# A change to a kernel

A Trainium2 kernel in raw Bass. Each change is traced through the code before it is run; then its result is given, and at the end why.

## The inputs

From the reference program:

~~~python
D_MODEL = 1024
BATCH = 1
SEQ = 1024
DEPTH = 2
DEC_BATCH = 8
DEC_SEQ = 4
PAST_LEN = 256
PAGE_SIZE = 128
N_MIXERS = 2
N_CONV_LAYERS = (DEPTH + 1) // 2
N_ATTN_LAYERS = DEPTH // 2
N_HEADS = 16
HEAD_DIM = D_MODEL // N_HEADS
CONV_WIDTH = 3
D_FF = 2816
Q_BLOCK = 128
NORM_EPS = 1e-6
SB_BIAS_MEAN = -6.0
kernel_name = "hybrid_shortconv_stickbreaking_convffn_step"
_drawn_inputs = setup_inputs
def setup_inputs(seed: int = 0) -> dict:
    key = jax.random.key(seed)
    ks = jax.random.split(key, 24)
    n_pages = PAST_LEN // PAGE_SIZE
    n_used = DEC_BATCH * n_pages
    n_pool = (5 * n_used + 3) // 4
    nrm = jax.random.normal
    f32 = jnp.float32
    d, w = D_MODEL, CONV_WIDTH
    perm = jax.random.permutation(ks[0], n_pool)[:n_used]
    page_table = perm.reshape(DEC_BATCH, n_pages).astype(jnp.int32)
    return {
        "x_prompt": nrm(ks[1], (BATCH, SEQ, d), f32),
        "x_sample": nrm(ks[2], (DEC_BATCH, DEC_SEQ, d), f32),
        "cache_k": nrm(ks[3], (N_ATTN_LAYERS, n_pool, PAGE_SIZE, N_HEADS, HEAD_DIM), f32),
        "cache_v": nrm(ks[4], (N_ATTN_LAYERS, n_pool, PAGE_SIZE, N_HEADS, HEAD_DIM), f32),
        "state_conv": nrm(ks[5], (N_CONV_LAYERS, DEC_BATCH, w - 1, d), f32),
        "state_ffn": nrm(ks[6], (DEPTH, DEC_BATCH, w - 1, D_FF), f32),
        "page_table": page_table,
        "norm_mix": 1.0 + 0.02 * nrm(ks[7], (DEPTH, d), f32),
        "norm_ffn": 1.0 + 0.02 * nrm(ks[8], (DEPTH, d), f32),
        "norm_final": 1.0 + 0.02 * nrm(ks[9], (d,), f32),
        "w_sc_in": nrm(ks[10], (N_CONV_LAYERS, d, 3 * d), f32) * d ** -0.5,
        "w_sc_dw": nrm(ks[11], (N_CONV_LAYERS, w, d), f32) * w ** -0.5,
        "w_sc_out": nrm(ks[12], (N_CONV_LAYERS, d, d), f32) * d ** -0.5,
        "w_qkv": nrm(ks[13], (N_ATTN_LAYERS, d, 3 * d), f32) * d ** -0.5,
        "w_o": nrm(ks[14], (N_ATTN_LAYERS, d, d), f32) * d ** -0.5,
        "sb_bias": SB_BIAS_MEAN + 0.5 * nrm(ks[19], (N_ATTN_LAYERS, N_HEADS), f32),
        "w_ffn_up": nrm(ks[15], (DEPTH, d, 2 * D_FF), f32) * d ** -0.5,
        "w_ffn_dw": nrm(ks[16], (DEPTH, w, D_FF), f32) * w ** -0.5,
        "b_ffn_dw": 0.01 * nrm(ks[17], (DEPTH, D_FF), f32),
        "w_ffn_down": nrm(ks[18], (DEPTH, D_FF, d), f32) * D_FF ** -0.5,
    }
def setup_inputs(seed=0):
    import zlib
    import numpy as np
    out = dict(_drawn_inputs(seed))
    spreads = {}
    factors = {'norm_final': 8.123,
     'sb_bias': 29.728,
     'b_ffn_dw': 8.0,
     'cache_k': 8.0,
     'cache_v': 8.0,
     'w_o': 8.0}
    for name, (base, spread) in spreads.items():
        noise = np.random.default_rng([zlib.crc32(name.encode()), seed]).standard_normal(out[name].shape)
        drawn = base * np.exp(spread * noise) if base else spread * noise
        out[name] = __import__('jax').numpy.asarray(drawn.astype(out[name].dtype))
    for name, factor in factors.items():
        out[name] = (out[name] * factor).astype(out[name].dtype)
    return out
~~~

## The kernel

This version passes the check below. Parts that the changes do not touch are left out, as marked.

~~~python
import concourse.bass as bass
from concourse import mybir
from contextlib import ExitStack
P = 128
D = 1024
KC = D // P
SEQ = 1024
NB, NT = 8, 4
NS = NB * NT
T = SEQ + NS
TJ = 3
TW = T // TJ
# ... lines 13 to 15 left out
H, DH = 16, 64
PAGES, PG = 2, 128
PAST = PAGES * PG
# ... lines 19 to 28 left out
RAW, SPLIT = 2, 3
# ... lines 30 to 63 left out
RING, QUAD_BANK, MEAN_BANK = 6, 6, 7
FIRST_BANK = [0, 1, 2, 3, 4, 5, 0, 1, 2]
# ... lines 66 to 70 left out
QT = SEQ // P
STEPS = QT
TILE = [QT - 1 - s for s in range(STEPS)]
WIDTH = [P * (i + 1) for i in TILE]
WIDE = [i >= 4 for i in TILE]
N_WIDE = sum(WIDE)
CHUNKS = 3 * TJ
PER_HEAD = 2 * STEPS
PER_TURN = 2 * (STEPS + N_WIDE)
PER_SECOND = 2 * N_WIDE
PER_VALUES = STEPS + N_WIDE
TURN_0, VALUES_0, FIRST_0, OUT_0 = 4, 5, 1, 1
# ... lines 83 to 94 left out
def pair_count(pair, more=None):
    if more is None:
        return lambda per, n: pair * per + n
    return lambda per, n: pair * (2 * per) + (more * per + n)
Y_BY_DVE = (0, 4, 8)
Y_BY_POOL = [KC - n for n in Y_BY_DVE]
def build(nc, x_in, weights, taps_sc, taps_ffn, state_sc, state_ffn, gains, bias_heads, bias_rows,
# ... lines 102 to 105 left out
    ds = bass.ds
    ctx = ExitStack()
    with ctx:
# ... lines 109 to 112 left out
        top = [base]
        def at(offset, name, shape, dt):
            return nc.alloc_sbuf_tensor_at(name, shape, dt, offset=offset)
        def size(shape, dt):
            n = 1
            for d in shape[1:]:
                n *= d
            return -(-n * (2 if dt == bf16 else 4) // 32) * 32
        def sb(name, shape, dt=f32):
            t = at(top[0], name, shape, dt)
            top[0] += size(shape, dt)
            assert top[0] <= base + arena, name
            return t
        x = sb("x", [P, KC, T])
        h_at = top[0]
        h_hi = sb("h_hi", [P, KC, T], f32r)
        h_lo = sb("h_lo", [P, KC, T], f32r)
        h_end = top[0]
# ... lines 131 to 134 left out
        ident = sb("ident", [P, P])
        ident_b = sb("ident_b", [P, P], bf16)
        diag_b = sb("diag_b", [P, P], bf16)
        new_b = sb("new_b", [P, NB // 2, NS], bf16)
# ... lines 139 to 145 left out
        bias_r = sb("bias_r", [P, 2])
# ... lines 147 to 150 left out
        page_row = sb("page_row", [1, NB * PAGES], i32)
        rstd = sb("rstd", [P, T])
        overlay = top[0]
        mixed = sb("mixed", [P, KC, T])
        after_mixed = top[0]
        ext = [sb(f"ext{n}", [P, T + CW - 1]) for n in range(2)]
        smp = [sb(f"smp{n}", [P, NB, CW - 1 + NT]) for n in range(2)]
        y = [sb(f"y{n}", [P, T]) for n in range(2)]
        square = [sb(f"square{n}", [P, T]) for n in range(2)]
        total = sb("total", [P, T])
        c_gate = [sb(f"c_gate{n}", [P, T]) for n in range(2)]
        new_ffn = sb("new_ffn", [P, FC, (1 + NB) * (CW - 1)])
        rstd2 = total
        quad = sb("quad", [P, TW])
        top[0] = overlay
        a_hi = sb("a_hi", [P, 2, 2, T], f32r)
        a_lo = sb("a_lo", [P, 2, 2, T], f32r)
        assert top[0] == after_mixed
        q_s = sb("q_s", [P, KC, NS])
# ... lines 170 to 179 stand in the diff
        w_second = [sb(f"w_second{h}", [P, 4, P]) for h in range(2)]
        top[0] = base
        beta = [[sb(f"beta{n}{h}", [P, SEQ]) for h in range(2)] for n in range(2)]
        keep = [sb(f"keep{h}", [P, SEQ]) for h in range(2)]
# ... lines 184 to 199 stand in the diff
        x_spill = nc.dram_tensor("x_spill", (KC, P, T), f32, kind="Internal").ap()
        bank = [ctx.enter_context(nc.psum_tensor(f"bank{n}", [P, 3 if n < 2 else 2, 512], f32)) for n in range(3)]
        out = [bank[0], bank[1]]
        spare = bank[2]
        def result(s):
            return out[s][:, :, 0:TW]
        score = [out[1][:, 0:2, :].rearrange("p a b -> p (a b)"), spare[:, :, :].rearrange("p a b -> p (a b)")]
        def prompt_block(n):
            return slice(n % TJ * TW, min((n % TJ + 1) * TW, SEQ))
        def wide(t):
            return t.rearrange("p (a b) -> p a b", a=TJ)
        def projected(n):
            return bank[n // 3][:, n % 3, 0:TW]
        def tokens(j):
# ... lines 214 to 221 stand in the diff
        def sem(name):
            return ctx.enter_context(nc.semaphore(name))
        raw_loaded = [sem(f"raw_loaded{n}") for n in range(RAW)]
        w_high = sem("w_high")
        w_split = sem("w_split")
# ... lines 227 to 235 left out
        s_o_rows = sem("s_o_rows")
        s_o_turned = sem("s_o_turned")
# ... lines 238 to 249 left out
        made = sem("made")
        x_spilled = sem("x_spilled")
        x_back = sem("x_back")
        lin_full = sem("lin_full")
        lin_taken = sem("lin_taken")
        q_copied = sem("q_copied")
        k_copied = sem("k_copied")
        qk_high = sem("qk_high")
        qk_ready = sem("qk_ready")
        v_copied = sem("v_copied")
        k_stored = sem("k_stored")
        v_stored = sem("v_stored")
        att_out = sem("att_out")
# ... lines 263 to 281 left out
        keep_done = sem("keep_done")
# ... lines 283 to 287 left out
        pv_done = sem("pv_done")
        page_k_in = [sem(f"page_k_in{n}") for n in range(4)]
        page_v_in = [sem(f"page_v_in{n}") for n in range(4)]
        page_ids = sem("page_ids")
        s_set = sem("s_set")
        s_scored = sem("s_scored")
        s_beta = sem("s_beta")
        s_keep = sem("s_keep")
        s_scan = sem("s_scan")
        s_weighed = sem("s_weighed")
        s_turned = sem("s_turned")
        s_wt = sem("s_wt")
        s_full = sem("s_full")
        s_vturned = sem("s_vturned")
        s_vnew = sem("s_vnew")
        s_out = sem("s_out")
# ... lines 304 to 308 left out
            if Y_BY_DVE[j]:
                engine.wait_ge(y_made, sum(Y_BY_DVE[:j + 1]))
        @block.sync
        def _(sp):
            def load_tile(n, slot):
# ... lines 314 to 321 stand in the diff
            for j in range(1, TJ):
                for g in range(2):
                    rows = slice(g * KC // 2, (g + 1) * KC // 2)
                    sp.dma_start(x[:, rows, tokens(j)],
                                 x_in[rows, :, tokens(j)].rearrange("f p t -> p f t")).then_inc(x_rest[j - 1][g], 16)
                if j == 1:
                    load_tile(1, 1)
            sp.dma_start(tap_sc[:, :, :], taps_sc).then_inc(consts, 16)
            sp.dma_start(st_sc[:, :, :, :], state_sc).then_inc(state_loaded, 16)
            sp.dma_start(page_row[:, :], pages).then_inc(page_ids, 16)
            sp.dma_start(tap_ffn[:, :, :], taps_ffn).then_inc(consts, 16)
            sp.dma_start(ident[:, :], ident_in).then_inc(consts, 16)
            sp.dma_start(ident_b[:, :], ident_b_in).then_inc(consts, 16)
            sp.dma_start(diag_b[:, :], mask_diag).then_inc(consts, 16)
            for n in range(2, UNROLL):
                load_tile(n, n % RAW)
            sp.dma_start(new_b[:, :, :], mask_new).then_inc(consts, 16)
            sp.dma_start(bias_h[:, 0, :], bias_heads).then_inc(consts, 16)
            sp.dma_start(bias_r[:, 0:1], bias_rows).then_inc(consts, 16)
            sp.dma_start(st_ffn[:, :, :, :], state_ffn).then_inc(state_loaded, 16)
            early = T_WO + SPLIT + 1
            assert early % UNROLL == 0
            with sp.Fori(1, early // UNROLL) as i:
# ... lines 345 to 367 stand in the diff
                    load_tile(i * UNROLL + (early + u), u % RAW)
            for n in range(rest - rest % UNROLL, rest):
                load_tile(early + n, n % RAW)
            for j in range(TJ):
                y_ready(sp, j)
                sp.dma_start(y_out[KC // 2:KC, :, tokens(j)].rearrange("f p t -> p f t"),
                             y_rows[:, KC // 2:KC, tokens(j)]).then_inc(stored, 16)
        @block.gpsimd
        def _(pool):
            def split_tile(n, slot, ring, nth):
                pool.wait_ge(raw_loaded[slot], nth * 16)
                pool.wait_ge(w_used, n + 1)
                pool.sem_inc(split_begun, 1)
# ... lines 381 to 384 left out
            pool.sem_inc(w_used, SPLIT - 1)
# ... lines 386 to 390 left out
            for j in range(TJ - 1):
                pool.wait_ge(rstd_made, TJ * 4 + j + 1)
                for f in range(Y_BY_DVE[j], KC):
                    pool.wait_ge(y_gained, sum(Y_BY_POOL[:j]) + f - Y_BY_DVE[j] + 1)
                    nc.gpsimd.tensor_tensor(y_rows[:, f, tokens(j)], y_rows[:, f, tokens(j)], rstd[:, tokens(j)],
                                            ALU.mult).then_inc(y_by_pool, 1)
        @block.tensor
        def _(pe):
            def three(o, w, c0, hi, lo, first, last, counts=False):
                mm = nc.tensor.matmul(o, w_hi[w][:, c0:c0 + P], hi, start=first, stop=False)
# ... lines 401 to 413 left out
            def linear(tile, ring, s, fill, midway=None):
                pe.wait_ge(w_split, tile + (RAW + 1))
                pe.wait_ge(taken[s], fill + 1)
                for k in range(KC):
                    for j in range(TJ):
                        mm = three(out[s][:, j, 0:TW], ring, k * P, h_hi[:, k, tokens(j)],
# ... lines 420 to 423 left out
            def first_linear(tile, s, fill, h_base):
                pe.wait_ge(w_split, tile + (RAW + 1))
                pe.wait_ge(taken[s], fill + 1)
                for j in range(TJ):
                    for k in range(KC):
                        pe.wait_ge(h_ready, h_base + j * KC + k + 1)
                        mm = three(out[s][:, j, 0:TW], tile % SPLIT, k * P, h_hi[:, k, tokens(j)],
                                   h_lo[:, k, tokens(j)], k == 0, k == KC - 1, k == j == 0)
                mm.then_inc(full[s], 1)
            def last_linear(tile, s, fill):
                pe.wait_ge(w_split, tile + (RAW + 1))
                pe.wait_ge(taken[s], fill + 1)
                for j in range(TJ):
                    for k in range(KC):
                        mm = three(out[s][:, j, 0:TW], tile % SPLIT, k * P, h_hi[:, k, tokens(j)],
# ... lines 439 to 541 left out
            def scores(count, s, par):
                i, width = TILE[s], WIDTH[s]
                pe.wait_ge(keep_done, count(PER_HEAD, 2 * s + 2))
                parts = ((q_hi, k_hi), (q_hi, k_lo), (q_lo, k_hi))
                for n0 in range(0, width, 512):
                    n1 = min(n0 + 512, width)
                    for part, (q, k) in enumerate(parts):
                        for h in range(2):
                            rows = slice(DH * h, DH * h + DH)
                            nc.tensor.matmul(score[h][:, n0:n1], q[par][rows, i * P:(i + 1) * P], k[par][rows, n0:n1],
                                             start=part == 0, stop=part == 2 and n1 < width)
                for h in range(2):
                    nc.tensor.matmul(score[h][:, width - P:width], ident_b[:, :], diag_b[:, :],
                                     start=False, stop=True).then_inc(scored, 1)
            def project(count, n, bank_n, half=None, h_base=None):
                w, j = n // TJ, n % TJ
                ring = (T_QKV + w) % SPLIT
                for k in range(KC) if half is None else range(half * KC // 2, (half + 1) * KC // 2):
# ... lines 560 to 563 left out
                    mm = three(projected(bank_n), ring, k * P, h_hi[:, k, j * TW:(j + 1) * TW],
                               h_lo[:, k, j * TW:(j + 1) * TW], k == 0, k == KC - 1, j == k == 0)
                    if k == KC - 1:
                        mm.then_inc(lin_full, 1)
            def turn(count, s, u):
                for h in range(2):
                    if u == 0:
                        pe.wait_ge(weighed, count(PER_HEAD, 2 * s + h + 2))
                    if u == 1:
                        pe.wait_ge(first_copied, count(PER_HEAD, 2 * s + h + 1 + FIRST_0))
                    elif s == 0:
                        pe.wait_ge(v_ready, count(2, 2))
                    elif WIDE[s - 1]:
                        pe.wait_ge(second_copied, count(PER_SECOND, second_done(s - 1) - 1 + h))
                    else:
                        pe.wait_ge(first_copied, count(PER_HEAD, 2 * (s - 1) + h + 1 + FIRST_0))
                    for b in blocks(s, u):
                        mm = nc.tensor.transpose(turned[h][:, (b - 4 * u) * P:(b - 4 * u + 1) * P],
                                                 beta[s % 2][h][:, b * P:(b + 1) * P], ident[:, :])
                    mm.then_inc(turn_done, 1)
            def turn_v(count):
                pe.wait_ge(lin_taken, count(CHUNKS, CHUNKS))
                pe.wait_ge(first_copied, count(PER_HEAD, FIRST_0))
                for b in range(QT):
# ... lines 588 to 597 stand in the diff
                        pe.wait_ge(att_out, count(2, 1 + OUT_0))
                else:
                    pe.wait_ge(second_copied, count(PER_SECOND, second_done(s)))
                w = (w_first, w_second)[u]
                for b in blocks(s, u):
                    for h in range(2):
                        cols = slice(DH * h, DH * h + DH)
                        mm = nc.tensor.matmul(attended[cols, i % 4 * P:(i % 4 + 1) * P], v_rows[:, b, cols],
                                              w[h][:, b - 4 * u, :], start=b == 0, stop=b == i)
                mm.then_inc(pv_done, 1)
            def attend(count, after, par):
                for s in range(STEPS):
                    if s + 1 < STEPS:
                        scores(count, s + 1, par)
                    elif after is not None:
                        pe.wait_ge(qk_ready, after(2 * TJ, 2 * TJ))
                        scores(after, 0, 1 - par)
# ... lines 615 to 618 left out
                    if after is not None:
                        pe.wait_ge(lin_taken, after(CHUNKS, s))
# ... lines 621 to 624 left out
                    if after is not None:
                        if s == STEPS - 1:
                            pe.wait_ge(lin_taken, after(CHUNKS, STEPS))
# ... lines 628 to 630 left out
                    values(count, s, 0)
                    if WIDE[s]:
                        turn(count, s, 1)
            first = pair_count(0)
            for n in range(CHUNKS):
                if n < RING:
                    pe.wait_ge(block_taken, TAKEN_FFN0 + BLOCKS - RING + n + 1)
                else:
                    pe.wait_ge(lin_taken, n - RING + 1)
# ... lines 640 to 643 left out
                if n == 1:
                    fold_mean(2, 2)
                if n == 2 * TJ:
                    pe.wait_ge(qk_ready, 2 * TJ)
# ... lines 648 to 722 stand in the diff
            fold_mean(4, 2)
        @block.scalar
        def _(act):
            def act_op(o, i, func=ACT.Copy, **kw):
                return nc.scalar.activation(o, i, func, **kw)
# ... lines 728 to 730 left out
            act.sem_inc(convolved, 2)
            def high(nth, f, j):
                act_op(h_hi[:, f, tokens(j)], x[:, f, tokens(j)], scale=gain[:, nth, f:f + 1]).then_inc(h_high, 1)
            def square_block(nth, f, j, nth_square):
                if nth_square >= 2:
                    act.wait_ge(summed, SUM_BASE[nth] + nth_square - 1)
                act_op(square[f % 2][:, tokens(j)], x[:, f, tokens(j)], ACT.Square).then_inc(squared, 1)
            def square_in_ring(nth, c):
                if c >= SQUARE_RING:
                    act.wait_ge(quads, QUADS * (nth // 4) + (c - SQUARE_RING) // 4 + 1)
                act_op(square_of(c), x[:, c % KC, tokens(c // KC)], ACT.Square).then_inc(squared, 1)
            def copy_sums(nth, j):
# ... lines 743 to 745 left out
                act_op(quad[:, :], projected(QUAD_BANK)).then_inc(quad_copied, 1)
            def root(nth, j, n):
                act.wait_ge(mean_full, TJ * nth + j + 1)
                act_op(total[:, tokens(j)], projected(n), ACT.Sqrt, bias=eps[:, 0:1]).then_inc(root_made, 1)
# ... lines 750 to 814 left out
            def split_mixed(ready):
                for j in range(TJ):
                    for f in range(KC):
                        ready(f, j)
                        act_op(h_hi[:, f, tokens(j)], mixed[:, f, tokens(j)]).then_inc(h_high, 1)
# ... lines 820 to 904 left out
            def store_v(count):
                act.wait_ge(lin_taken, count(CHUNKS, CHUNKS))
                act.dma_start(v_out[ds(count(1, 0), 1), :, :].rearrange("o p t -> p (o t)"),
                              v_t[:, :]).then_inc(v_stored, 16)
                new_tokens(count, v_s, v_t, v_copied)
            def sigmoids(count, s, par):
                for h in range(2):
                    width = WIDTH[s]
                    act.wait_ge(scored, count(PER_HEAD, 2 * s + h + 1))
                    before = s - 2
                    act.wait_ge(turn_done, count(PER_TURN, turns(before, int(WIDE[before]), h) + TURN_0))
                    act_op(beta[s % 2][h][:, 0:width], score[h][:, 0:width], ACT.Sigmoid,
                           bias=bias_pair[par][:, 0, h:h + 1]).then_inc(beta_done, 1)
                    act.wait_ge(scanned, count(PER_HEAD, 2 * s + h + 1))
                    act_op(keep[h][:, 0:width], score[h][:, 0:width], ACT.Sigmoid, scale=-1.0,
                           bias=bias_pair[par][:, 1, h:h + 1]).then_inc(keep_done, 1)
            def copy_first(count, s):
                n = len(blocks(s, 0))
                act.wait_ge(pv_done, count(PER_VALUES, values_done(s - 1, 0) + VALUES_0))
                for h in range(2):
                    act.wait_ge(turn_done, count(PER_TURN, turns(s, 0, h) + TURN_0))
                    act_op(w_first[h][:, 0:n, :].rearrange("p a b -> p (a b)"),
                           turned[h][:, 0:n * P]).then_inc(first_copied, 1)
            def take_attended(count, s, u, half):
                act.wait_ge(pv_done, count(PER_VALUES, values_done(s, u) + VALUES_0))
                act_op(mixed[:, ds(count(1, 0), 1), 512 * half:512 * half + 512].rearrange("p o t -> p (o t)"),
                       attended).then_inc(att_out, 1)
            def attend(count, after, par):
                for s in range(STEPS):
# ... lines 934 to 946 left out
                    if s == 4:
                        if after is None:
                            act.wait_ge(k_stored, 16 * KC + 16)
                        take_attended(count, 3, 1, 1)
                    copy_first(count, s)
                    if s == STEPS - 1:
                        take_attended(count, s, 0, 0)
            for f in range(KC):
                act.dma_start(x_spill[f, :, :], x[:, f, :]).then_inc(x_spilled, 16)
            first = pair_count(0)
# ... lines 957 to 961 left out
            bias_of(first, 0)
            act.wait_ge(x_spilled, 16 * KC)
            sigmoids(first, 0, 0)
            with act.Fori(0, (KC - 2) // 2) as i:
# ... lines 966 to 991 stand in the diff
            final_norm()
            for j in range(TJ):
                y_ready(act, j)
                act.dma_start(y_out[0:KC // 2, :, tokens(j)].rearrange("f p t -> p f t"),
                              y_rows[:, 0:KC // 2, tokens(j)]).then_inc(stored, 16)
            act.wait_ge(stored, 16 * (3 + 2 * TJ))
            act.wait_ge(k_stored, 16 * KC + 16)
            act.wait_ge(v_stored, 16 * KC)
        @block.vector
        def _(dve):
            V = nc.vector
            for s in range(2):
                dve.sem_inc(taken[s], 1)
            dve.sem_inc(scanned, 2)
            dve.sem_inc(keep_done, 2)
            dve.sem_inc(k_stored, 16)
            dve.sem_inc(k_copied, 1)
            dve.sem_inc(q_copied, 1)
            dve.sem_inc(turn_done, TURN_0)
# ... lines 1011 to 1017 stand in the diff
            V.memset(eps[:, :], EPS).then_inc(made, 1)
            V.memset(fold[:, :], 1.0 / 32).then_inc(made, 1)
            for n in range(2):
                V.memset(ext[n][:, 0:CW - 1], 0.0).then_inc(made, 1)
            def low(nth, f, j):
                dve.wait_ge(h_high, H_BASE[nth] + KC * j + f + 1)
                V.scalar_tensor_tensor(h_lo[:, f, tokens(j)], x[:, f, tokens(j)], gain[:, nth, f:f + 1],
                                       h_hi[:, f, tokens(j)].bitcast(f32), ALU.mult, ALU.subtract).then_inc(h_ready, 1)
# ... lines 1026 to 1092 left out
            def split_mixed(h_base, j):
                for f in range(KC):
                    dve.wait_ge(h_high, h_base + KC * j + f + 1)
                    V.tensor_tensor(h_lo[:, f, tokens(j)], mixed[:, f, tokens(j)], h_hi[:, f, tokens(j)].bitcast(f32),
                                    ALU.subtract).then_inc(h_ready, 1)
# ... lines 1098 to 1201 left out
            def take(count, n, par, reuse):
# ... lines 1203 to 1215 left out
                bank_n = 0 if reuse is not None else FIRST_BANK[n]
# ... lines 1217 to 1229 left out
            def copy_second(count, s):
                n = len(blocks(s, 1))
                dve.wait_ge(pv_done, count(PER_VALUES, values_done(s - 1 if s else 3 - STEPS, 1) + VALUES_0))
                for h in range(2):
                    dve.wait_ge(turn_done, count(PER_TURN, turns(s, 1, h) + TURN_0))
                    V.tensor_copy(w_second[h][:, 0:n, :].rearrange("p a b -> p (a b)"),
                                  turned[h][:, 0:n * P]).then_inc(second_copied, 1)
            def copy_v(count):
                dve.wait_ge(v_turned, count(1, 1))
                for n in range(2):
                    V.tensor_copy(v_rows[:, 4 * n:4 * n + 4, :].rearrange("p a b -> p (a b)"),
                                  turned[n]).then_inc(v_ready, 1)
            def weigh(count, s, h):
                n, width, w = 2 * s + h, WIDTH[s], beta[s % 2][h]
                dve.wait_ge(beta_done, count(PER_HEAD, n + 1))
                dve.wait_ge(keep_done, count(PER_HEAD, n + 3))
                dve.wait_ge(weighed, count(PER_HEAD, n + 1))
                back = keep[h][:, width - 1:0:-1]
                V.tensor_tensor_scan(prod[:, width - 1:0:-1], back, back, 1.0,
                                     ALU.mult, ALU.bypass).then_inc(scanned, 1)
                dve.wait_ge(scanned, count(PER_HEAD, n + 3))
                V.tensor_tensor(w[:, 0:width - 1], w[:, 0:width - 1], prod[:, 1:width],
                                ALU.mult).then_inc(weighed, 1)
            def attend(count, after, par):
                for s in range(STEPS):
# ... lines 1255 to 1265 left out
                    elif after is not None:
                        take(after, s, 1 - par, count)
                        weigh(after, 0, 0)
                        take(after, s + 1, 1 - par, count)
            first = pair_count(0)
# ... lines 1271 to 1277 left out
            for n in range(2, CHUNKS - 2):
                take(first, n, 0, None)
                low_qk(first, n - 2, 0)
            low_qk(first, 2 * TJ - 1, 0)
            weigh(first, 0, 0)
            for n in range(CHUNKS - 2, CHUNKS):
                take(first, n, 0, None)
            with dve.Fori(0, (KC - 2) // 2) as i:
# ... lines 1286 to 1307 stand in the diff
                last.then_inc(s_set, 1)
            def sample_weigh(bp):
                dve.wait_ge(s_beta, bp + 1)
# ... lines 1311 to 1350 stand in the diff
            norm_of_projection(3, "wo", B_WO)
            ffn(1)
            final_norm()
def kernel(**inputs):
    import numpy as np
# ... lines 1356 to 1359 left out
    def by_features(v):
        v = v.reshape(v.shape[:-1] + (v.shape[-1] // P, P))
        return np.moveaxis(np.moveaxis(v, -1, 0), -1, 1)
    def tiles(w, order):
        k, n = w.shape
        t = w.reshape(k // P, P, n // P, P).transpose(2, 1, 0, 3).reshape(n // P, P, k)
        return t[order]
    tokens = np.concatenate([a["x_prompt"].reshape(SEQ, D), a["x_sample"].reshape(NS, D)])
# ... lines 1368 to 1370 left out
    def ffn(layer):
# ... lines 1372 to 1374 left out
        rows = [up[0:4]]
# ... lines 1376 to 1423 left out
    v_p, v_s = by_tokens(got["v_out"])
# ... lines 1425 to 1434 left out
~~~

## The check

Each version is built for the chip and then run in the instruction-level simulator with its race detector on. The run must end, and the outputs must be finite and agree with the reference within bounds. A version can fail by a data race, a semaphore race, a deadlock, NaN or inf, wrong values, a read of memory that it has not written, or a refusal by the build. The simulator fills memory that was never written with NaN and refuses most reads of bytes that still belong to an earlier tile.

## Change 1, to the kernel above

~~~diff
--- before.py
+++ after.py
@@ -170,10 +170,9 @@
         k_s = sb("k_s", [P, KC, NS])
         v_s = sb("v_s", [P, KC, NS])
         after_s = top[0]
-        q_hi = [sb(f"q_hi{n}", [P, SEQ], f32r) for n in range(2)]
-        q_lo = [sb(f"q_lo{n}", [P, SEQ], f32r) for n in range(2)]
-        k_hi = [sb(f"k_hi{n}", [P, SEQ], f32r) for n in range(2)]
-        k_lo = [sb(f"k_lo{n}", [P, SEQ], f32r) for n in range(2)]
+        sample_at = top[0]
+        q_hi, q_lo, k_hi, k_lo = zip(*([sb(f"{name}{n}", [P, SEQ], f32r) for name in ("q_hi", "q_lo", "k_hi", "k_lo")]
+                                       for n in range(2)), strict=True)
         q_t = v_t = sb("v_t", [P, T])
         k_t = mixed[:, KC - 1, :]
         v_rows = sb("v_rows", [P, QT, P])
@@ -184,16 +183,13 @@
         prod = sb("prod", [P, SEQ])
         w_first = [sb(f"w_first{h}", [P, 4, P]) for h in range(2)]
         assert top[0] <= h_at
-        top[0] = h_at
-        page_k = [sb(f"page_k{n}", [P, KC, PAGES, PG]) for n in range(4)]
-        page_v = [sb(f"page_v{n}", [P, PAGES, D]) for n in range(4)]
-        assert top[0] <= h_end
-        top[0] = after_s
-        q_rows = [sb(f"q_rows{n}", [P, KC * (P + 2 * NT)]) for n in range(2)]
+        pages_at = [at(h_at, "pages_hi", [P, KC, T], f32), at(h_at + size([P, KC, T], f32), "pages_lo", [P, KC, T], f32)]
+        top[0] = sample_at
+        q_rows = sb("q_rows", [P, KC * (P + 2 * NT)])
         v_new = sb("v_new", [NS, D])
-        o_rows = [sb(f"o_rows{n}", [P, D // 2]) for n in range(2)]
-        beta_s = [sb(f"beta_s{n}", [P, PAST + NS]) for n in range(2)]
-        keep_s = [sb(f"keep_s{n}", [P, PAST + NS]) for n in range(2)]
+        o_rows = sb("o_rows", [P, D // 2])
+        beta_s = sb("beta_s", [P, PAST + NS])
+        keep_s = sb("keep_s", [P, PAST + NS])
         prod_s = sb("prod_s", [P, PAST + NS])
         w_ts = sb("w_ts", [P, PAGES + 1, P])
         y_rows = at(h_at, "y_rows", [P, KC, T], f32)
@@ -214,8 +210,12 @@
             return slice(j * TW, (j + 1) * TW)
         turned = [out[0][:, 2, :], out[1][:, 2, :]]
         attended = out[0][:, 1, :]
-        o_s = [out[0][:, n, :] for n in range(2)]
-        o_turned = [spare[:, n, :] for n in range(2)]
+        sample_bank = out[0][:, 0, :]
+        def page_k(n):
+            return pages_at[n // 2][:, :, 2 * PG * (n % 2):2 * PG * (n % 2) + 2 * PG]
+        def page_v(n, g):
+            c = 4 * (n % 2) + 2 * g
+            return pages_at[n // 2][:, c:c + 2, 512:1024]
         def square_of(c):
             n = c % SQUARE_RING
             return (square + c_gate)[n // TJ][:, tokens(n % TJ)]
@@ -314,8 +314,6 @@
                 sp.wait_ge(w_split, n + 1)
                 sp.dma_start(raw[slot][:, :], weights[ds(n, 1), :, :].rearrange("o p n -> p (o n)")).then_inc(raw_loaded[slot], 16)
             sp.sem_inc(w_split, RAW)
-            sp.sem_inc(s_scored, 2)
-            sp.sem_inc(s_full, 2)
             load_tile(0, 0)
             for f in range(1, KC, 2):
                 sp.dma_start(x[:, f, tokens(0)], x_in[f, :, tokens(0)]).then_inc(x_loaded[f], 16)
@@ -345,23 +343,33 @@
                 for u in range(UNROLL):
                     load_tile(i * UNROLL + u, u % RAW)
             sp.wait_ge(page_ids, 16)
-            sp.wait_ge(lin_taken, CHUNKS * KC)
-            with sp.Fori(0, 2) as i:
-                for pair in range(2):
-                    def page(n, g):
-                        return sp.value_load(page_row[0:1, ds(i * 8 + n * PAGES + g, 1)],
-                                             min_val=0, max_val=cache_k.shape[0] - 1)
-                    ids = [page(n, g) for n in (2 * pair, 2 * pair + 1) for g in range(PAGES)]
-                    sp.wait_ge(s_scored, i * 2 + (pair + 1))
-                    for n in (2 * pair, 2 * pair + 1):
-                        for g in range(PAGES):
-                            sp.dma_start(page_k[n][:, :, g, :],
-                                         cache_k[ds(ids[n % 2 * PAGES + g], 1), :, :, :].rearrange("o p c t -> p (o c) t")).then_inc(page_k_in[n], 16)
-                    sp.wait_ge(s_full, i * 2 + (pair + 1))
-                    for n in (2 * pair, 2 * pair + 1):
-                        for g in range(PAGES):
-                            sp.dma_start(page_v[n][:, g, :],
-                                         cache_v[ds(ids[n % 2 * PAGES + g], 1), :, :].rearrange("o p n -> p (o n)")).then_inc(page_v_in[n], 16)
+            def page(n, g):
+                return sp.value_load(page_row[0:1, n * PAGES + g:n * PAGES + g + 1],
+                                     min_val=0, max_val=cache_k.shape[0] - 1)
+            for bp in range(NB // 2):
+                ids = [page(n, g) for n in (2 * bp, 2 * bp + 1) for g in range(PAGES)]
+                if bp == 0:
+                    sp.wait_ge(lin_taken, CHUNKS * KC - 1)
+                if bp >= 2:
+                    sp.wait_ge(s_scored, bp - 1)
+                for b in range(2):
+                    n = 2 * (bp % 2) + b
+                    for g in range(PAGES):
+                        sp.dma_start(page_k(n)[:, :, g * PG:(g + 1) * PG],
+                                     cache_k[ds(ids[2 * b + g], 1), :, :, :].rearrange("o p c t -> p (o c) t")).then_inc(page_k_in[n], 16)
+                if bp == 0:
+                    sp.wait_ge(lin_taken, CHUNKS * KC)
+                if bp >= 2:
+                    sp.wait_ge(s_full, bp - 1)
+                for b in range(2):
+                    n = 2 * (bp % 2) + b
+                    for g in range(PAGES):
+                        sp.dma_start(page_v(n, g), cache_v[ds(ids[2 * b + g], 1), :, :].rearrange("o p (a n) -> p (o a) n", a=2)
+                                     ).then_inc(page_v_in[n], 16)
+            sp.wait_ge(x_spilled, 16 * KC)
+            sp.wait_ge(pv_done, PER_VALUES * KC + VALUES_0)
+            for f in range(KC):
+                sp.dma_start(x[:, f, :], x_spill[f, :, :]).then_inc(x_back, 16)
             rest = N_TILES - early
             with sp.Fori(0, rest // UNROLL) as i:
                 for u in range(UNROLL):
@@ -588,10 +596,12 @@
                     mm = nc.tensor.transpose(turned[b // 4][:, b % 4 * P:(b % 4 + 1) * P],
                                              v_t[:, b * P:(b + 1) * P], ident[:, :])
                 mm.then_inc(v_turned, 1)
-            def values(count, s, u):
+            def values(count, s, u, new_values=False):
                 i = TILE[s]
                 if u == 0:
                     pe.wait_ge(first_copied, count(PER_HEAD, 2 * s + 2 + FIRST_0))
+                    if new_values and s == 0:
+                        pe.wait_ge(s_vnew, 2)
                     if s == 0:
                         pe.wait_ge(att_out, count(2, OUT_0))
                     elif s == 4:
@@ -648,75 +658,86 @@
                     scores(first, 0, 0)
             for pair in range(KC - 1):
                 attend(pair_count(pair), pair_count(pair + 1), pair % 2)
-            attend(pair_count(KC - 1), None, 1)
-            pe.wait_ge(att_out, 2 * KC + OUT_0)
-            pe.wait_ge(keep_done, PER_HEAD * KC + 2)
-            pe.wait_ge(v_copied, KC)
-            for c in range(KC):
-                mm = nc.tensor.transpose(score[1][0:NS, c * P:(c + 1) * P], v_s[:, c, :], ident[:, :])
-            mm.then_inc(s_vturned, 1)
+            def turn_new():
+                pe.wait_ge(v_copied, KC)
+                pe.wait_ge(att_out, 2 * (KC - 1) + OUT_0)
+                for c in range(KC):
+                    to = (sample_bank, attended)[c // 4]
+                    mm = nc.tensor.transpose(to[0:NS, c % 4 * P:(c % 4 + 1) * P], v_s[:, c, :], ident[:, :])
+                mm.then_inc(s_vturned, 1)
             def sample_scores(bp):
+                if bp:
+                    pe.wait_ge(s_out, bp)
+                else:
+                    pe.wait_ge(s_vnew, 1)
                 pe.wait_ge(s_set, bp + 1)
-                bank_s = out[1][:, bp % 2, :]
                 for b in range(2):
                     pe.wait_ge(page_k_in[2 * (bp % 2) + b], (bp // 2 + 1) * 32)
                 for cc in range(KC // 2):
                     for b in range(2):
                         for g in range(2):
                             c, r = cc + g * KC // 2, 64 * b + 32 * g
-                            nc.tensor.matmul(bank_s[r:r + 32, 0:PAST], q_rows[bp % 2][:, c * P + r:c * P + r + 32],
-                                             page_k[2 * (bp % 2) + b][:, c, :, :].rearrange("p g t -> p (g t)"),
+                            nc.tensor.matmul(sample_bank[r:r + 32, 0:PAST], q_rows[:, c * P + r:c * P + r + 32],
+                                             page_k(2 * (bp % 2) + b)[:, c, :],
                                              start=cc == 0, stop=cc == KC // 2 - 1, skip_group_check=True)
                 for cc in range(KC // 2):
                     for b in range(2):
                         for g in range(2):
                             c, r = cc + g * KC // 2, 64 * b + 32 * g
-                            nc.tensor.matmul(bank_s[r:r + 32, PAST:PAST + NS], q_rows[bp % 2][:, c * P + r:c * P + r + 32],
+                            nc.tensor.matmul(sample_bank[r:r + 32, PAST:PAST + NS], q_rows[:, c * P + r:c * P + r + 32],
                                              k_s[:, c, :], start=cc == 0, stop=False, skip_group_check=True)
-                nc.tensor.matmul(bank_s[:, PAST:PAST + NS], ident_b[:, :], new_b[:, bp, :], start=False,
+                nc.tensor.matmul(sample_bank[:, PAST:PAST + NS], ident_b[:, :], new_b[:, bp, :], start=False,
                                  stop=True, skip_group_check=True).then_inc(s_scored, 1)
             def sample_turn(bp):
                 pe.wait_ge(s_weighed, bp + 1)
-                w = beta_s[bp % 2]
                 for g in range(PAGES):
-                    nc.tensor.transpose(out[1][:, 2, g * P:(g + 1) * P], w[:, g * P:(g + 1) * P], ident[:, :])
-                nc.tensor.transpose(out[1][0:NS, 2, PAST:PAST + P], w[:, PAST:PAST + NS],
+                    nc.tensor.transpose(sample_bank[:, g * P:(g + 1) * P], beta_s[:, g * P:(g + 1) * P], ident[:, :])
+                nc.tensor.transpose(sample_bank[0:NS, PAST:PAST + P], beta_s[:, PAST:PAST + NS],
                                     ident[:, :]).then_inc(s_turned, 1)
             def sample_values(bp):
                 pe.wait_ge(s_wt, bp + 1)
-                if bp >= 2:
-                    pe.wait_ge(s_o_rows, bp - 1)
                 for r in range(0, P, 32):
                     g = r // 32 % 2
-                    nc.tensor.matmul(o_s[bp % 2][r:r + 32, :], w_ts[0:NS, PAGES, r:r + 32],
+                    nc.tensor.matmul(sample_bank[r:r + 32, :], w_ts[0:NS, PAGES, r:r + 32],
                                      v_new[:, 512 * g:512 * g + 512], start=True, stop=False, skip_group_check=True)
                 for b in range(2):
                     pe.wait_ge(page_v_in[2 * (bp % 2) + b], (bp // 2 + 1) * 32)
                 for page in range(PAGES):
                     for r in range(0, P, 32):
                         b, g = r // 64, r // 32 % 2
-                        mm = nc.tensor.matmul(o_s[bp % 2][r:r + 32, :], w_ts[:, page, r:r + 32],
-                                              page_v[2 * (bp % 2) + b][:, page, 512 * g:512 * g + 512], start=False,
+                        mm = nc.tensor.matmul(sample_bank[r:r + 32, :], w_ts[:, page, r:r + 32],
+                                              page_v(2 * (bp % 2) + b, page)[:, g, :], start=False,
                                               stop=page == PAGES - 1, skip_group_check=True)
                 mm.then_inc(s_full, 1)
             def sample_out(bp):
                 pe.wait_ge(s_o_rows, bp + 1)
-                pe.wait_ge(s_out, max(bp, 1))
                 for cc in range(KC // 2):
-                    mm = nc.tensor.transpose(o_turned[bp % 2][:, cc * P:(cc + 1) * P],
-                                             o_rows[bp % 2][:, cc * P:(cc + 1) * P], ident[:, :])
+                    mm = nc.tensor.transpose(sample_bank[:, cc * P:(cc + 1) * P], o_rows[:, cc * P:(cc + 1) * P], ident[:, :])
                 mm.then_inc(s_o_turned, 1)
-            sample_scores(0)
-            pe.wait_ge(s_vnew, 1)
-            for bp in range(NB // 2):
-                if bp + 1 < NB // 2:
-                    sample_scores(bp + 1)
-                if bp:
-                    sample_out(bp - 1)
-                sample_turn(bp)
-                sample_values(bp)
-            sample_out(NB // 2 - 1)
-            pe.wait_ge(s_out, NB // 2 + 1)
+            def attend_last(count):
+                for s in range(STEPS):
+                    bp = s // 2
+                    if s + 1 < STEPS:
+                        scores(count, s + 1, 1)
+                    if s == 0:
+                        turn_v(count)
+                        turn_new()
+                    elif WIDE[s - 1]:
+                        values(count, s - 1, 1)
+                    if s % 2:
+                        sample_turn(bp)
+                    elif s:
+                        sample_out(bp - 1)
+                    turn(count, s, 0)
+                    if s % 2:
+                        sample_values(bp)
+                    else:
+                        sample_scores(bp)
+                    values(count, s, 0, True)
+                    if WIDE[s]:
+                        turn(count, s, 1)
+                sample_out(NB // 2 - 1)
+            attend_last(pair_count(KC - 1))
             tiles_of("wo", T_WO, H_WO)
             ffn(1)
             sum_four(4, QUADS - 1)
@@ -966,26 +987,56 @@
                 for q in range(2):
                     attend(pair_count(i, q), pair_count(i, q + 1), q)
             attend(pair_count(KC - 2), pair_count(KC - 1), 0)
-            attend(pair_count(KC - 1), None, 1)
-            for f in range(KC):
-                act.dma_start(x[:, f, :], x_spill[f, :, :]).then_inc(x_back, 16)
+            def copy_new():
+                act.wait_ge(s_vturned, 1)
+                for n, bank_n in enumerate((sample_bank, attended)):
+                    act_op(v_new[:, 512 * n:512 * n + 512], bank_n[0:NS, :]).then_inc(s_vnew, 1)
             def sample_sigmoids(bp):
-                act.wait_ge(s_scored, bp + 3)
-                z = out[1][:, bp % 2, 0:PAST + NS]
-                act_op(beta_s[bp % 2][:, :], z, ACT.Sigmoid, bias=bias_r[:, 0:1]).then_inc(s_beta, 1)
-                act_op(keep_s[bp % 2][:, :], z, ACT.Sigmoid, scale=-1.0, bias=bias_r[:, 1:2]).then_inc(s_keep, 1)
+                act.wait_ge(s_scored, bp + 1)
+                if bp:
+                    act.wait_ge(s_turned, bp)
+                z = sample_bank[:, 0:PAST + NS]
+                act_op(beta_s[:, :], z, ACT.Sigmoid, bias=bias_r[:, 0:1]).then_inc(s_beta, 1)
+                act_op(keep_s[:, :], z, ACT.Sigmoid, scale=-1.0, bias=bias_r[:, 1:2]).then_inc(s_keep, 1)
+            def sample_copy(bp):
+                act.wait_ge(s_turned, bp + 1)
+                if bp:
+                    act.wait_ge(s_full, bp)
+                act_op(w_ts[:, 0:PAGES, :].rearrange("p a b -> p (a b)"), sample_bank[:, 0:PAST])
+                act_op(w_ts[0:NS, PAGES, :], sample_bank[0:NS, PAST:PAST + P]).then_inc(s_wt, 1)
             def sample_rows(bp):
-                act.wait_ge(s_full, bp + 3)
-                if bp >= 2:
-                    act.wait_ge(s_o_turned, bp - 1)
-                act_op(o_rows[bp % 2][:, :], o_s[bp % 2]).then_inc(s_o_rows, 1)
-            sample_sigmoids(0)
-            for bp in range(NB // 2):
-                if bp + 1 < NB // 2:
-                    sample_sigmoids(bp + 1)
-                sample_rows(bp)
-            act.wait_ge(s_out, NB // 2 + 1)
-            split_mixed(lambda f, j: None)
+                act.wait_ge(s_full, bp + 1)
+                if bp:
+                    act.wait_ge(s_o_turned, bp)
+                act_op(o_rows[:, :], sample_bank).then_inc(s_o_rows, 1)
+            def attend_last(count):
+                for s in range(STEPS):
+                    bp = s // 2
+                    if s == 0:
+                        store_v(count)
+                    if s + 1 < STEPS:
+                        sigmoids(count, s + 1, 1)
+                    if s == 0:
+                        copy_new()
+                    if s == 4:
+                        act.wait_ge(k_stored, 16 * KC + 16)
+                        take_attended(count, 3, 1, 1)
+                    if s % 2:
+                        sample_copy(bp)
+                    copy_first(count, s)
+                    if s % 2:
+                        sample_rows(bp)
+                    else:
+                        sample_sigmoids(bp)
+                take_attended(count, STEPS - 1, 0, 0)
+            attend_last(pair_count(KC - 1))
+            def attended_all(f, j):
+                if f == 0:
+                    if j == 1:
+                        act.wait_ge(s_full, NB // 2)
+                    if j == 2:
+                        act.wait_ge(s_out, NB // 2)
+            split_mixed(attended_all)
             norm_of_projection(3, "wo", B_WO)
             act.preload_act_table(ACT.Silu)
             ffn(1)
@@ -1011,7 +1062,6 @@
             dve.sem_inc(pv_done, VALUES_0)
             dve.sem_inc(first_copied, FIRST_0)
             dve.sem_inc(att_out, OUT_0)
-            dve.sem_inc(s_out, 1)
             dve.sem_inc(a_ready, 2)
             dve.sem_inc(weighed, 1)
             V.memset(mean[:, :], 1.0 / D).then_inc(made, 1)
@@ -1286,22 +1336,14 @@
                 for q in range(2):
                     attend(pair_count(i, q), pair_count(i, q + 1), q)
             attend(pair_count(KC - 2), pair_count(KC - 1), 0)
-            attend(pair_count(KC - 1), None, 1)
-            dve.wait_ge(pv_done, PER_VALUES * KC + VALUES_0)
-            dve.wait_ge(q_copied, KC + 1)
-            dve.wait_ge(k_copied, KC + 1)
-            dve.wait_ge(v_copied, KC)
-            dve.wait_ge(k_stored, 16 * KC + 16)
-            dve.wait_ge(v_stored, 16 * KC)
-            for n in range(2):
-                V.memset(q_rows[n][:, :], 0.0).then_inc(made, 1)
-            dve.wait_ge(made, 7)
             def sample_q(bp):
-                if bp >= 2:
-                    dve.wait_ge(s_scored, bp + 1)
+                if bp:
+                    dve.wait_ge(s_scored, bp)
+                else:
+                    dve.wait_ge(q_copied, KC + 1)
                 for h in range(2):
                     rows = slice(DH * h, DH * h + DH)
-                    o = q_rows[bp % 2][rows, :].rearrange("p (c r) -> p c r", c=KC)[:, :, 0:P]
+                    o = q_rows[rows, :].rearrange("p (c r) -> p c r", c=KC)[:, :, 0:P]
                     o = o.rearrange("p c (b r) -> p c b r", b=2)[:, :, :, h * NT:(h + 1) * NT]
                     q = q_s[rows, :, bp * 2 * NT:(bp + 1) * 2 * NT].rearrange("p c (b t) -> p c b t", b=2)
                     last = V.tensor_copy(o, q)
@@ -1311,40 +1353,47 @@
                 dve.wait_ge(s_keep, bp + 1)
                 if bp:
                     dve.wait_ge(s_weighed, bp)
-                n, w, back = PAST + NS, beta_s[bp % 2], keep_s[bp % 2][:, PAST + NS - 1:0:-1]
+                n, back = PAST + NS, keep_s[:, PAST + NS - 1:0:-1]
                 V.tensor_tensor_scan(prod_s[:, n - 1:0:-1], back, back, 1.0, ALU.mult, ALU.bypass).then_inc(s_scan, 1)
                 dve.wait_ge(s_scan, bp + 1)
-                V.tensor_tensor(w[:, 0:n - 1], w[:, 0:n - 1], prod_s[:, 1:n], ALU.mult).then_inc(s_weighed, 1)
-            def sample_copy(bp):
-                dve.wait_ge(s_turned, bp + 1)
-                V.tensor_copy(w_ts[:, 0:PAGES, :].rearrange("p a b -> p (a b)"), out[1][:, 2, 0:PAST])
-                V.tensor_copy(w_ts[0:NS, PAGES, :], out[1][0:NS, 2, PAST:PAST + P]).then_inc(s_wt, 1)
+                V.tensor_tensor(beta_s[:, 0:n - 1], beta_s[:, 0:n - 1], prod_s[:, 1:n], ALU.mult).then_inc(s_weighed, 1)
             def sample_take(bp):
                 dve.wait_ge(s_o_turned, bp + 1)
                 for h in range(2):
                     rows = slice(DH * h, DH * h + DH)
                     o = mixed[rows, :, SEQ + bp * 2 * NT:SEQ + (bp + 1) * 2 * NT].rearrange("p (g c) (b t) -> p c b g t", g=2, b=2)
-                    r = o_turned[bp % 2][rows, :].rearrange("p (c b g r) -> p c b g r", c=KC // 2, b=2, g=2)
+                    r = sample_bank[rows, :].rearrange("p (c b g r) -> p c b g r", c=KC // 2, b=2, g=2)
                     for c in range(KC // 2):
                         last = V.tensor_copy(o[:, c, :, :, :], r[:, c, :, :, 8 * c + 4 * h:8 * c + 4 * h + NT])
                 last.then_inc(s_out, 1)
-            sample_q(0)
-            dve.wait_ge(s_vturned, 1)
-            V.tensor_copy(v_new[:, :], score[1][0:NS, :]).then_inc(s_vnew, 1)
-            sample_q(1)
-            sample_weigh(0)
-            for bp in range(NB // 2):
-                sample_copy(bp)
-                if bp + 2 < NB // 2:
-                    sample_q(bp + 2)
-                if bp + 1 < NB // 2:
-                    sample_weigh(bp + 1)
-                if bp:
-                    sample_take(bp - 1)
-            sample_take(NB // 2 - 1)
+            def attend_last(count):
+                V.memset(q_rows[:, :], 0.0).then_inc(made, 1)
+                for s in range(STEPS):
+                    bp = s // 2
+                    if s and WIDE[s - 1]:
+                        copy_second(count, s - 1)
+                    weigh(count, s, 1)
+                    if s == 0:
+                        copy_v(count)
+                        dve.wait_ge(made, 6)
+                        sample_q(0)
+                    elif s % 2 == 0:
+                        sample_take(bp - 1)
+                        sample_q(bp)
+                    if s + 1 < STEPS:
+                        weigh(count, s + 1, 0)
+                    if s % 2 == 0:
+                        sample_weigh(bp)
+                sample_take(NB // 2 - 1)
+            attend_last(pair_count(KC - 1))
+            dve.wait_ge(pv_done, PER_VALUES * KC + VALUES_0)
+            dve.wait_ge(k_copied, KC + 1)
+            dve.wait_ge(v_copied, KC)
+            dve.wait_ge(k_stored, 16 * KC + 16)
+            dve.wait_ge(v_stored, 16 * KC)
             for n in range(2):
                 V.memset(ext[n][:, 0:CW - 1], 0.0).then_inc(made, 1)
-            dve.wait_ge(made, 9)
+            dve.wait_ge(made, 8)
             for j in range(TJ):
                 split_mixed(H_WO, j)
             dve.wait_ge(x_back, 16 * KC)
~~~

### Trace

1. Hunks in order.
- SBUF: q_hi/q_lo/k_hi/k_lo regrouped by n; `sample_at`; pages as column slices of `pages_hi`/`pages_lo` over h_hi/h_lo; q_rows, o_rows, beta_s, keep_s become single.
- PSUM: `sample_bank = out[0][:, 0, :]` replaces o_s, o_turned and the score banks for sampling.
- SP: initial incs of s_scored/s_full removed; page loop unrolled with new waits; x_back moved here from ACT.
- PE: `values(..., new_values)`, `turn_new`, single-bank sample steps, `attend_last`.
- ACT: `copy_new`, `sample_copy`, `attend_last`, `attended_all`.
- DVE: s_out initial inc removed; waits on k_copied, v_copied, k_stored, v_stored and pv_done moved behind `attend_last`; `made` thresholds 6 and 8.

2. Sample buffers over index 0. `sample_at` equals after_s, so they overlay q_hi0, q_lo0, k_hi0, k_lo0, which are 4 x 4096 = 16384 bytes. Sum: 4352 + 4096 + 2048 + 3 x 1152 + 1536 = 15488, which fits. Pair 7 uses par 1. Does the memset of q_rows meet pair 6's scores? DVE has already run `weigh(after, 0, 0)`, which waits on beta_done of pair 7; ACT's sigmoid waited on `scored`, and PE matmuls complete in program order (the Trainium skill, TensorE page). Pair 6's reads are finished. Closed.

3. Pages over h_hi/h_lo. page_k(0) and (1) take columns 0:512 and page_v 512:1024. The first load waits `CHUNKS * KC - 1` = 71, so only chunk 8 may be open, reading columns 704:1056 (w=2, j=2). No overlap. page_v waits 72. Reuse: bp 2 waits s_scored 1 and s_full 1, bp 3 waits 2 and 2. page_k_in takes 2 x 16 per use, matching the 32 and 64 waited for. page_v(n, g)[:, g', :] picks the same 512 columns as the old slice. Closed.

4. One bank for all sampling. turn_new writes sample_bank after turn_v waited lin_taken 72, and attended after att_out 15, meaning all 14 earlier takes plus OUT_0. sample_scores(0) waits s_vnew 1 (the copy of sample_bank); values(0,0) waits s_vnew 2 (the copy of attended). Then scores -> s_keep/s_weighed -> turn -> s_wt -> values -> s_o_rows -> out -> s_out -> next scores. Each PE write follows the reader's increment, so no two engines meet in the bank. Closed.

5. Does the interleaving lock up? At s=0 PE issues scores(1), turn_v, turn_new, turn(0,0), sample_scores(0), values(0,0), turn(0,1). DVE does weigh(0,1), copy_v, sample_q(0), weigh(1,0), then sample_weigh(0), which needs ACT's sample_sigmoids(0), which needs s_scored 1. PE gets there: v_ready and weighed are already given, s_set 1 comes from sample_q(0), and s_vnew from copy_new after sigmoids(1). At s=1 values(0,1) needs copy_second(0), the next DVE work. sample_turn(0) has s_weighed 1; ACT's sample_copy gives s_wt; sample_values gives s_full; sample_rows follows. At s=2 sample_out(0) gives s_o_turned 1; sample_take(0) gives s_out 1; sample_q(1) has s_scored 1. At s=7 sample_rows(3) precedes the closing sample_out(3). No cycle.

6. Tail. `made`: five earlier (mean, eps, fold, two ext) + q_rows = 6, + two ext = 8. split_mixed j=0 writes h_hi columns 0:352 after ACT saw s_scored 4; j=1 waits s_full 4 before columns past 512; j=2 waits s_out 4 before reading sample columns. x_back waits pv_done for all values, after the last reads of beta and w_first. The ext memsets over q_s and q_rows follow s_o_turned 4. Closed.

7. The moved waits, one by one. k_copied: PE reads k_s in sample_scores. PE waits s_vnew, incremented by ACT after its earlier work; new_tokens is an ACT helper in `store_v`, and the k call stands in left-out lines. If it is on ACT too, strict FIFO orders it. v_copied is waited by turn_new. v_stored: v_t is not rewritten in attend_last. k_stored remains.

8. k_stored. `k_t = mixed[:, KC - 1, :]`, so a DMA storing k of pair 7 reads mixed[:, 7, :]. sample_take writes `mixed[rows, :, SEQ + bp * 2 * NT:SEQ + (bp + 1) * 2 * NT]` over all features "(g c)", feature 7 (g=1, c=3) included. sample_take(0) writes mixed[:, 7, 1024:1032] and sample_take(1) writes 1032:1040. Those are the sample-token columns of k_t. The old DVE waited `k_stored, 16 * KC + 16` = 144 before any sample work. Now that wait stands after attend_last.

9. Does another engine carry that order to DVE? sample_take(0), at s=2, waits s_o_turned 1 <- PE sample_out(0) <- s_o_rows 1 <- ACT sample_rows(0) at s=1. sample_take(1), at s=4, leads back to ACT sample_rows(1) at s=3. ACT's only wait in attend_last is `if s == 4: act.wait_ge(k_stored, 16 * KC + 16)`, later than both in ACT's order. sample_take(2), at s=6, depends on sample_rows(2) at s=5 and is covered. SP's waits in the page loop are lin_taken, s_scored and s_full, none of them k_stored. PE waits on none.

10. Could the order come earlier? The k store and the waits in `take` are left out. Threshold 144 is the DVE's initial 16 plus 8 stores, so it names pair 7's own store. The retained wait at s == 4, guarding take_attended into the same row, shows the code treating that store as open during pair 7. The Trainium skill's DMA page says a completed DMA is known only from the full semaphore increment; having issued it long before orders nothing. The store's columns are not printed; the matching v store sends the whole `v_t[:, :]`, and v_out is divided into prompt and sample tokens, so a k store of the full row is the natural reading.

11. Weighing. Space, banks, counts and progress close. The open item is DVE writing mixed[:, 7, 1024:1040] in sample_take(0) and (1) while the DMA reading k_t for pair 7 has no completion wait on any printed path to it. In time the store has probably finished, so values may be right, but nothing orders the two. The forecast is a data race in SBUF, with some doubt because the store and its possible earlier waits are in left-out lines.

Verdict before the run: it fails with a data race (chance of passing: 27 in 100).

### Result

The version failed with a data race.

~~~text
RaceCondition: Single-core race (core 0)
WRITE(mixed_81) without proper synchronization with prior op READ(mixed_81) that updates k_stored to 144, but this WRITE only waited on k_stored >= 128. The prior op is SDMA packets on HWDGE queue of Activation (qActDynamicHW) engines 0,1,2,3,4,5,6,7,8,9,10,11,12,13,14,15 (#29 on engine 0).
Prior Instruction I-19680 : ACT DMACopy wait:S[lin_taken]>=66 out=[dt.float32@k_out_set+946176:[[1056, 128], [1, 1056]]] in=[dt.float32@mixed_81_set+7392:[[8448, 128], [1, 1056]]] queue=qActDynamicHW mode=Copy oob_is_err=True cce_op=AluOpType.bypass single_packet=False ant_dge_precooked=True  update:S[k_stored]+=16
Current Instruction I-22058 : DVE TensorCopy out=[dt.float32@mixed_81_set+4192:[[8448, 64], [4, 2], [4224, 2], [1, 4]]] in=[dt.float32@bank0_set+408:[[1536, 64], [32, 4], [1, 4]]] 
~~~

## Trying a fix

Steps 8 and 9 found it: the DMA at `mixed_81_set+7392` reads row 7 whole, and the DVE write at 4192 = 3 * 1056 + 1024, step 4224, is `sample_take(0)`, c=3, ordered only to `k_stored` 128. DVE needs 144 before its first take.

~~~diff
--- before.py
+++ after.py
@@ -1360,4 +1360,6 @@
             def sample_take(bp):
                 dve.wait_ge(s_o_turned, bp + 1)
+                if bp == 0:
+                    dve.wait_ge(k_stored, 16 * KC + 16)
                 for h in range(2):
                     rows = slice(DH * h, DH * h + DH)
~~~

The count 144 is the initial 16 plus eight stores, so `sample_take(0)` now follows the last read of `k_t`, and later takes follow in DVE order. The store was issued on `lin_taken` 66, within pair 7's projections, so waiting for it should close no cycle. No space or count changes. The remaining risk is a second race in sampling steps 1 to 3 or the tail, which the run never reached; the reuse waits traced there appear sound. Chance of passing: 86 in 100.

The patched version failed with a data race.

~~~text
RaceCondition: Single-core race (core 0)
READ(mixed_81) without proper synchronization with prior op WRITE(mixed_81) which is Activation instruction #895, but this READ is only synchronized with Activation instructions through #893.
Prior Instruction I-19932 : ACT Activation wait:S[pv_done]>=101 out=[dt.float32@mixed_81_set+7392:[[8448, 128], [1, 512]]] in=[dt.float32@bank0_set+512:[[1536, 128], [1, 512]], 0, 1, 0] func=ActivationFunctionType.Copy  update:S[att_out]++1
Current Instruction I-19940 : ACT Activation out=[dt.float32r@h_hi_50_set+7392:[[8448, 128], [1, 352]]] in=[dt.float32@mixed_81_set+7392:[[8448, 128], [1, 352]], 0, 1, 0] func=ActivationFunctionType.Copy  update:S[h_high]++1
~~~

### A second try, on top of the first

The first fault is gone: `k_stored` no longer appears, and another race that it hid now shows. Both instructions are on ACT. The prior one, #895, is `take_attended(count, STEPS - 1, 0, 0)`, which writes columns 0:512 of `mixed` feature 7 (7392 = 7 * 1056). The current one is `split_mixed` at f=7, j=0, which reads columns 0:352 of that row, synchronized only through #893. In the old code PE waited `att_out` `2 * KC + OUT_0` = 17 before sampling, and ACT's later wait on `s_out` carried that back. The change removed both; queue order on one engine does not order a read after a write. ACT must wait for 17 before `split_mixed`. There the wait covers every take and, through `h_high`, DVE's own split and what PE does after `h_ready`.

~~~diff
--- before.py
+++ after.py
@@ -1037,4 +1037,5 @@
                     if j == 2:
                         act.wait_ge(s_out, NB // 2)
+            act.wait_ge(att_out, 2 * KC + OUT_0)
             split_mixed(attended_all)
             norm_of_projection(3, "wo", B_WO)
~~~

`att_out` starts at 1 and gets two increments per pair, so 17 is reached exactly when the last take completes. ACT issues that take before the wait, and `pv_done` for it depends on nothing later in ACT's order, so no deadlock arises. Nothing in space or counts changes. PE's next use of the banks likely follows `h_ready`, which now carries this wait. A further race in the left-out tail is the main risk. Chance of passing: 82 in 100.

The patched version passed the check.

The run confirms that both reported races are gone; it was the simulator, not a chip. Both patches cure their faults. The second also makes rows 0 to 6 of the split wait for the last take, though only row 7 reads what that take wrote. "The change removed both" is too strong: a wait `act.wait_ge(s_out, NB // 2)` remains at `j == 2`. That is too late for row 7 at `j == 0`, and with PE's wait gone it no longer carries `att_out` 17.

## Why change 1 failed

Step 10 states the deciding rule for the first race: only the full increment shows that a DMA is done. Before the change, `dve.wait_ge(k_stored, 16 * KC + 16)` stood ahead of all sample work.

The second race is a read after a write on one engine, which by the Trainium skill's VectorE page AWS's compiler treats as needing a semaphore; the message shows that the seven activations between the two here did not order them. `pe.wait_ge(att_out, 2 * KC + OUT_0)`, carried back by ACT's wait on `s_out` ahead of the split, had protected it.

On a chip a late store could send attention output into `k_out`. The store is issued long before, so a hit is possible but not shown (not run).

The trace in hindsight. The forecast was right. Steps 8 and 9 decided it. Steps 7 and 10 rested on left-out lines; the message settles step 10's doubt, since the store covers the full row.

Step 6 closed the tail too early. It never tests `split_mixed` reading `mixed[:, 7, 0:352]` against `take_attended(count, STEPS - 1, 0, 0)`, both on ACT. Step 11 therefore named one open item where there were two. The run after the first try reported exactly that pair, and the patched version passes with an `att_out` wait ahead of the split.

To carry over. When a change moves a block of waits behind work that used to follow it, take each moved or dropped wait and ask which alias of the buffer, here `k_t` inside `mixed`, a DMA or another engine may still be reading when the moved-up work writes, and which later read on the same engine the wait had ordered.
